# A change to a kernel

A Trainium2 kernel in raw Bass. Each change is traced through the code before it is run; then its result is given, and at the end why.

## The inputs

From the reference program:

~~~python
D_MODEL = 1024
BATCH = 1
SEQ = 256
DEPTH = 2
HEAD_DIM = 64
BRANCH_WIDTH = D_MODEL
N_BRANCH = 3
SSM_INNER = BRANCH_WIDTH
SSM_HEAD_DIM = 64
SSM_HEADS = SSM_INNER // SSM_HEAD_DIM
SSM_GROUPS = 4
SSM_HEADS_PER_GROUP = SSM_HEADS // SSM_GROUPS
SSM_STATE = 128
SSM_CONV_DIM = SSM_INNER + 2 * SSM_GROUPS * SSM_STATE
CONV_WIDTH = 4
SSD_CHUNK = 128
SWA_HEADS = BRANCH_WIDTH // HEAD_DIM
SWA_KV_HEADS = 4
SWA_GROUP = SWA_HEADS // SWA_KV_HEADS
SWA_WINDOW = 128
SWA_BLOCK = 128
FOX_HEADS = BRANCH_WIDTH // HEAD_DIM
FOX_BLOCK = 128
ROPE_THETA = 10000.0
NORM_EPS = 1e-6
IN_SIZES = (SSM_CONV_DIM, SSM_INNER, SSM_HEADS,
            SWA_HEADS * HEAD_DIM, SWA_KV_HEADS * HEAD_DIM, SWA_KV_HEADS * HEAD_DIM, BRANCH_WIDTH,
            FOX_HEADS * HEAD_DIM, FOX_HEADS * HEAD_DIM, FOX_HEADS * HEAD_DIM, FOX_HEADS, BRANCH_WIDTH,
            N_BRANCH * D_MODEL)
N_IN = sum(IN_SIZES)
CTX_LEN = 256
GRID_W = 64
N_Q_HEADS = 8
N_KV_HEADS = 2
WINDOW = 128
N_MOD = 6
def setup_inputs(seed=0):
    out = dict(first_inputs(seed))
    for name, value in second_inputs(seed + 1).items():
        if name != "x":
            out[name + "_2"] = value
    return out
def setup_inputs(seed=0):
    import zlib
    import numpy as np
    out = dict(_drawn_inputs(seed))
    spreads = {}
    factors = {'conv_b': 5.548,
     'sinks': 8.0,
     'ctx_2': 3.284,
     'norm_mix_2': 8.0,
     'norm_ffn_2': 6.566,
     'attn_sink_2': 8.0,
     'pool_scale_2': 8.0}
    for name, (base, spread) in spreads.items():
        noise = np.random.default_rng([zlib.crc32(name.encode()), seed]).standard_normal(out[name].shape)
        drawn = base * np.exp(spread * noise) if base else spread * noise
        out[name] = __import__('jax').numpy.asarray(drawn.astype(out[name].dtype))
    for name, factor in factors.items():
        out[name] = (out[name] * factor).astype(out[name].dtype)
    return out
~~~

## The kernel

This version passes the check below. Parts that the changes do not touch are left out, as marked.

~~~python
from contextlib import ExitStack
from dataclasses import dataclass
import numpy as np
import concourse.bass as bass
from concourse import mybir
F = mybir.dt.float32
R = mybir.dt.float32r
ACT = mybir.ActivationFunctionType
ALU = mybir.AluOpType
AX = mybir.AxisListType
NR = 7
NS = 5
CH = 2048
HF = 1024
# ... lines 15 to 48 left out
class Marks:
# ... lines 50 to 53 left out
    def up(self, sem, *events, by=1):
        n = self.now[sem] = self.now.get(sem, 0) + by
        if self.sems is None:
            for ev in events:
                self.table.setdefault(ev, {})[sem] = n
            return None, by
        return self.sems[sem], by
    def at(self, *event):
        return self.table[event] if self.sems else {}
    def was(self, *event):
        return self.table.get(event, {}) if self.sems else {}
    def last(self, sem):
        return {sem: self.now.get(sem, 0)}
# ... lines 67 to 69 left out
    def wait_ge(self, *points):
        for point in points:
            for sem, n in point.items():
                if n > self.seen.get(sem, 0) and self.marks.sems:
                    self.e.wait_ge(self.marks.sems[sem], n)
                    self.seen[sem] = n
# ... lines 76 to 80 left out
def by_stream(ap):
    return ap.rearrange("p (z t) -> p z t", t=256)
# ... lines 83 to 110 left out
class Order:
# ... lines 112 to 117 left out
        self.width, self.late, self.sums = {}, [], {}
    def add(self, kind, **k):
        self.units.append(Unit(kind, **k))
    def bank(self):
        self.ng += 1
        return self.ng - 1
# ... lines 124 to 169 left out
    def early_split(self, on="dve"):
        if self.late:
            self.add("split", i=self.late.pop(0) + NS, x=(on,))
# ... lines 173 to 193 left out
    def gemm(self, kind, l, c, fn, nkt, ncol, tw, urgent=False, x=(), then=None):
        i = self.chunk(nkt * ncol, fn)
        nm, per = ncol // 128, 512 // tw
        parts = [(m0, min(nm, m0 + per)) for m0 in range(0, nm, per)]
# ... lines 198 to 220 left out
        for kind, c, fn, ncol, x, then in parts:
# ... lines 222 to 269 left out
    def small(self, l):
# ... lines 271 to 292 left out
        self.add(kind, l=l, c=c, i=i, g=(self.bank(),))
# ... lines 294 to 321 left out
    def gated_proj(self, l, br, perm, split):
# ... lines 323 to 335 left out
        if split:
            self.add("msplit", l=l, c=0)
            self.add("msplit", l=l, c=1)
            if l == 1:
                self.side.append(self.context_norm())
        proj(2)
        if split:
            self.add("msplit", l=l, c=2)
# ... lines 344 to 354 stand in the diff
            self.add("cond")
        self.late_splits()
        self.small(l)
        for g in range(4):
            for off, kind in ((O_QC, "q"), (O_KC, "k"))[not g:]:
# ... lines 360 to 364 left out
        for n, c in enumerate((4, 6, 5, 7, 0, 1, 2, 3)):
# ... lines 366 to 401 left out
    def rope_then(self, l, c):
        def g():
            yield
            self.add("swap", l=l, c=c)
            yield
            self.add("rope2", l=l, c=c)
        self.side.append(g())
# ... lines 409 to 415 stand in the diff
        self.some_mods(fill[2])
# ... lines 417 to 426 stand in the diff
        for n, (k, j, z) in enumerate(items):
            self.add(k + "1", l=l, c=n, s=(self.sbank(),), x=(j, z))
            if n:
                k0, j0, z0 = items[n - 1]
# ... lines 431 to 445 left out
    def block2(self, l):
        last = l == L - 1
# ... lines 448 to 451 left out
        if last:
            self.need_mods(l, 1)
            self.add("s1", l=l, x=(1, t))
            self.early_split()
# ... lines 456 to 563 left out
    def between(self):
# ... lines 565 to 567 left out
        b = self.rstd(2, (2, 1, 0))
        squares = self.squares(3)
        for k in range(0, 8, 2):
            self.add("plain", l=2, c=k, g=b)
# ... lines 572 to 574 left out
        b = self.rstd(3, (0, 1, 0))
# ... lines 576 to 591 left out
        if vg:
            self.later("glu", l=l, c=pr, x=(m0, min(2, m0 + 512 // tw)))
        return ()
    def whole(self):
        self.sums[0] = ()
# ... lines 597 to 603 stand in the diff
        self.every = 0
        self.add("c3", l=0)
        self.block2(0)
        self.block2(1)
        self.side.append(self.plain(7))
        self.drain()
        return self
class Tiles:
    def __init__(self, T):
        A, B, RB = T["A"], T["B"], T["RB"]
        self.raw, self.hi, self.lo, self.X, self.V, self.C1, self.C2 = (T[k] for k in (
            "raw", "hi", "lo", "X", "V", "C1", "C2"))
        self.MT = T["MT"]
        self.SM, self.MOD, self.S1S, self.RS, self.SQA, self.NT, self.T1, self.ST, self.CF, self.INI = (
            T[k] for k in ("SM", "MOD", "S1S", "RS", "SQA", "NT", "T1", "ST", "CF", "INI"))
        self.gb, self.sb, self.d = T["gb"], T["sb"], T["d"]
        E = T["E"]
        self.CU, self.SP, self.COL = E[0:64, 0:256], E[0:64, 256:512], E[:, 512:768]
        self.C32 = T["C32"][:, :].rearrange("p (k c) -> p k c", k=8)
        self.cond = self.SM[:, 0:16].rearrange("p (k c) -> p k c", k=8)
# ... lines 624 to 657 left out
        self.S0 = [E[:, 512 * i:512 * i + 512] for i in range(3)] + [self.SQA[:, :]]
        self.PW = self.c2("poolw").rearrange("p (j l d) -> p j l d", j=2, l=2)
    def vec(self, n, i, k=1):
        return self.V[:, VEC[n][0] + i:VEC[n][0] + i + k]
    def c1(self, n, a=0, b=None):
# ... lines 663 to 673 left out
    def bank(self, u):
        return (self.gb[u.g[0] % 4], ("gfree", u.g[0])) if u.g else (self.sb[u.s[0] % 4], ("sfree", u.s[0]))
# ... lines 676 to 693 left out
    def ssm(self, g):
# ... lines 695 to 703 left out
        out["acc"] = [self.COL[:, 64 * c + 4 * g:64 * c + 4 * g + 4] for c in range(2)]
        out["ds"] = self.SM[:, 32 + 4 * (g % 2):36 + 4 * (g % 2)]
        return out
    def pair(self, n):
# ... lines 708 to 714 stand in the diff
    q, up, at, was = Queue(e, M), M.up, M.at, M.was
    rows = [(u, h) for u in units for h in range({"split": 1, "mod": 2}.get(u.kind, 0))]
    def load(j):
        if j >= len(rows):
            return
        if j >= NR:
            old, h = rows[j - NR]
            q.wait_ge(at("split", old.i) if old.kind == "split" else at("modmm", old.l, old.c, h))
        w = rows[j][0].x[0]
        e.dma_start(t.raw[j % NR][:, 0:w], t.d["W"][j, :, 0:w]).then_inc(*up(f"w{j % NR}", ("raw", j), by=16))
    for i in range(2):
        e.dma_start(t.X[:, 4 * i:4 * i + 4, 0, :], t.d["X"][:, 4 * i:4 * i + 4, 0, :]).then_inc(*up(f"x{i}", ("x", 0, i), by=16))
    e.dma_start(t.C1[:, 0:256], t.d["C1"][:, 0:256]).then_inc(*up("c1", ("c1",), by=16))
    e.dma_start(t.V[:, 0:NVF], t.d["V"][:, 0:NVF]).then_inc(*up("v", ("v",), by=16))
    for j in range(NR):
        load(j)
    e.dma_start(t.V[:, NVF:NV], t.d["V"][:, NVF:NV]).then_inc(*up("vrest", ("vrest",), by=16))
    e.dma_start(t.C1[:, 256:NC1], t.d["C1"][:, 256:NC1]).then_inc(*up("rest", ("rest",), by=16))
    for u in units:
        l, g = u.l, u.c
        if u.kind in ("split", "mod"):
            load(u.x[1] + NR)
        if u.kind == "mod":
            load(u.x[1] + 1 + NR)
        if u.kind == "small3":
            q.wait_ge(at("cu", l))
            e.dma_start(t.d["CU"][l], t.CU).then_inc(*up("cu", ("cuout", l), by=16))
        if u.kind == "fox_prep":
            q.wait_ge(at("cuout", l), was("bcread", l, g - 1), was("layer", l - 1))
            src = t.d["CU"][l][32 + 4 * g:36 + 4 * g, :].unsqueeze(0).to_broadcast([128, 4, 256])
            e.dma_start(t.BC, src).then_inc(*up("bc", ("bc", l, g), by=16))
        if u.kind == "ssm0":
            q.wait_ge(at("cuout", l), at("conv2", l), at("foxout", l), was("ssmmm", l, g - 2), was("ssmx", l, g - 2))
            src = t.d["CU"][l][4 * g:4 * g + 4, :].unsqueeze(0).to_broadcast([128, 4, 256])
            e.dma_start(t.ssm(g)["ab"], src).then_inc(*up(f"ab{g % 2}", ("ab", l, g), by=16))
        if u.kind == "ctx":
            e.dma_start(t.X[:, :, 1, :], t.d["X"][:, :, 1, :]).then_inc(*up("ctx", ("ctx",), by=16))
            e.dma_start(t.C2[:, :], t.d["C2"]).then_inc(*up("c2", ("c2",), by=16))
        if u.kind == "swap":
            q.wait_ge(at("roperaw", l, g), at("foxout", l))
            raw, n = t.T1[:, (g % 2) * 512:(g % 2) * 512 + 512].rearrange("p (m t) -> p m t", t=256), f"swap{g % 2}"
            D = t.QB[:, 2 * g:2 * g + 2, :] if g < 4 else t.KB[:, :, :]
            for a, b in ((0, 32), (32, 0), (64, 96), (96, 64)):
                e.dma_start(D[a:a + 32], raw[b:b + 32]).then_inc(*up(n, ("swapped", l, g), by=16))
        if u.kind == "swap2":
# ... lines 760 to 762 left out
            D = (t.K2 if w == "k" else t.Q2[:, m, :])[:, 0:256]
            for a, b in ((0, 32), (32, 0), (64, 96), (96, 64)):
                e.dma_start(D[a:a + 32], t.T1[b:b + 32, p * 256:p * 256 + 256]).then_inc(*up(n, ("swapped2", l, w, m), by=16))
        if u.kind == "c3":
# ... lines 767 to 781 stand in the diff
        return t.gb[u.g[j] % 4]
    def sbank(u, j=0):
        q.wait_ge(was("sfree", u.s[j] - 4))
        return t.sb[u.s[j] % 4]
    def bank(u):
        return gbank(u) if u.g else sbank(u)
    def taken(u, i, k, nkt, ncol, *events):
        events = events if k + 1 == nkt else ()
        if events or (k + 1) * ncol % HF == 0:
            i.then_inc(*up("pe", ("used", u.i + k * ncol // HF), *events))
    def chan(u, nkt, ncol, tw, xh, xl, point, *events, ks=None):
        b = gbank(u)
        for k in ks or range(nkt):
            q.wait_ge(point(k))
            hi, lo = weights(u, k, ncol)
            for j, m in enumerate(range(u.x[0], u.x[1])):
                o, w = b[:, j * tw:(j + 1) * tw], slice(m * 128, m * 128 + 128)
                o = by_stream(o) if len(xh(k).shape) == 3 else o
                mm(o, hi[:, w], xh(k), start=k == 0 and j == 0, stop=False)
                mm(o, hi[:, w], xl(k), start=False, stop=False)
                i = mm(o, lo[:, w], xh(k), start=False, stop=k == nkt - 1 and m == u.x[1] - 1)
            taken(u, i, k, nkt, ncol, ("mm", u.i, u.x[0]), *events)
    def toks(u, nkt, ncol, c0, nc, xh, xl, blocks, point, part, ks=None):
        b = gbank(u)
        for k in ks or range(nkt):
            q.wait_ge(point(k))
            hi, lo = weights(u, k, ncol)
            for j, tb in enumerate(blocks):
                o, w = b[:, j * nc:(j + 1) * nc], slice(c0, c0 + nc)
                mm(o, xh(k, tb), hi[:, w], start=k == 0 and j == 0, stop=False)
                mm(o, xl(k, tb), hi[:, w], start=False, stop=False)
                i = mm(o, xh(k, tb), lo[:, w], start=False, stop=k == nkt - 1 and tb == blocks[-1])
            taken(u, i, k, nkt, ncol, ("mm", u.i, part))
    def idle(b, t_, part):
        src = t.C32.rearrange("p k c -> p (k c)") if t_ == 0 and part == 0 else t.C1
        for _ in range(IDLE.get(t_, (0, 0, 0))[part]):
# ... lines 818 to 832 left out
        return (lambda k: t.H2[:, k, 0]), (lambda k: t.HL2[:, k, 0])
    def block(x):
        return lambda k, tb: x[:, k, tb // 2, tb % 2 * 128:tb % 2 * 128 + 128]
    def rstd(u):
        (n, z0), s, one = blocks_of(u.l), u.l, t.ones[:, 0:1]
# ... lines 838 to 846 stand in the diff
        for p, (point, src, o) in enumerate(parts):
            q.wait_ge(at(*point))
            for z in range(n):
                i = mm(b[:, z:z + 1], src[:, (o + z) * 128:(o + z) * 128 + 128], one, start=p == 0 and z == 0,
                       stop=p == len(parts) - 1 and z == n - 1)
        i.then_inc(*up("pe", ("ssq", s), *([("nt", *u.n[1])] if 0 < s < 8 else [])))
# ... lines 853 to 859 stand in the diff
    def mod(u):
        q.wait_ge(at("cond"))
        b = gbank(u)
        for h in range(2):
            r, k = u.x[1] + h, 2 * (u.c % 4) + h
            q.wait_ge(at("raw", r))
            for c in range(4):
                i = mm(b[32 * c:32 * c + 32, 0:256], t.C32[:, k, :], t.raw[r % NR][:, c * 256:c * 256 + 256], start=h == 0,
                       stop=h == 1)
            i.then_inc(*up("pe", ("modmm", u.l, u.c, h)))
    def mod2(u):
# ... lines 871 to 877 left out
    def small(u, ks):
        b = gbank(u)
        for k in ks:
            q.wait_ge(at("h", u.l, k))
            hi, lo = weights(u, k, 128)
            mm(b[:, 0:256], hi, hh(k), start=k == 0, stop=False)
            mm(b[:, 0:256], hi, hl(k), start=False, stop=False)
            i = mm(b[:, 0:256], lo, hh(k), start=False, stop=k == 7)
# ... lines 886 to 991 left out
    def half2(u, c):
        b, (xh, xl) = gbank(u), h2(512)
        w, o = slice(128 * c, 128 * c + 128), by_stream(b[:, :])
        for k in range(8):
            q.wait_ge(at("h", 3 + 2 * u.l, k))
            hi, lo = weights(u, k, 256)
# ... lines 998 to 1095 left out
    todo = dict(rstd=rstd, rstdb=rstdb, mod=mod, mod2=mod2, q=of_h, k=of_h, conv=of_h, rope=of_h, z=of_h, gate=lambda u: of_h(u, ("gatemm", u.l)),
# ... lines 1097 to 1100 left out
    led = dict(small=small, q=of_h, uf=uf, up=ffup, wout2=wout2)
    for u in units:
        if u.kind in todo and not u.led:
            todo[u.kind](u)
# ... lines 1105 to 1110 left out
def scalar(e, units, t, M):
    q, up, at, was = Queue(e, M), M.up, M.at, M.was
    act, vec = e.activation, t.vec
    def gbank(u, m0=None):
        q.wait_ge(at("mm", u.i, u.x[0] if m0 is None else m0))
        return t.gb[u.g[0] % 4]
# ... lines 1117 to 1119 left out
    act(t.INI[64:128, :], t.INI[64:128, :], ACT.Sqrt).then_inc(*up("act"))
    def cond(u):
        act(t.SM[:, 0:16], vec("cond", 0, 16), ACT.Silu).then_inc(*up("act", ("silu",)))
        q.wait_ge(at("silu"))
        act(t.C32[:, :, 0:2], t.cond, ACT.Copy).then_inc(*up("act", ("cond",)))
# ... lines 1125 to 1135 stand in the diff
        tw, c0 = (256, 256) if s == 8 else (256, 0) if s == 3 else (TW[s], 0)
        for k in u.x:
            if k == 6:
                act(t.INI[64:128, :], vec("small", 4)[64:128, :], ACT.Sqrt).then_inc(*up("act"))
            if k == 0:
                o = t.SQA[:, c0:c0 + tw]
                q.wait_ge(was("ssq", s - 1) if s < 8 else {})
            else:
                h, n = u.n[k % 2]
                o = t.NT[:, h * 512:h * 512 + tw]
                q.wait_ge(at("sqadd", s, k - 2) if k > 2 else was("nt", h, n - 1))
            if s == 8:
                q.wait_ge(at("ctx"))
                x = t.X[:, k, 1, :]
            else:
# ... lines 1151 to 1162 stand in the diff
            q.wait_ge(at("n1", u.l, c), was("layer", u.l - 1))
            act(t.HH[:, 2 * c:2 * c + 2, :], two(t.sb[u.s[0] % 4]), ACT.Copy).then_inc(
                *up("act", ("h1", u.l, c), ("h", u.l, 2 * c), ("h", u.l, 2 * c + 1)))
    def mod(u):
        l, (j, r) = u.l, divmod(u.c, 4)
        if r == 0:
            q.wait_ge(was("modt", *mod_before(l, j, 2)), at("modmm", l, u.c, 1))
            act(t.MT[mod_slot(l, j)][:, :], t.gb[u.g[0] % 4][:, 0:256], ACT.Copy).then_inc(
                *up("act", ("mt", l, u.c), ("gfree", u.g[0])))
    def qk(u):
        q.wait_ge(was("layer", u.l - 1))
        D = t.QC if u.kind == "q" else t.KC
        act(D[:, 2 * u.c:2 * u.c + 2, :], two(gbank(u)), ACT.Copy).then_inc(
            *up("act", (u.kind, u.l, u.c), ("gfree", u.g[0])))
    def vproj(u):
# ... lines 1178 to 1182 left out
        act(D[:, :, u.c * 256:u.c * 256 + 256], two(gbank(u, 0)), ACT.Copy).then_inc(
            *up("act", (u.kind, u.l, u.c), ("gfree", u.g[0])))
    def conv(u):
        b, l = gbank(u), u.l
        q.wait_ge(was("layer", l - 1))
        for m in range(2):
            k = 2 * u.c + m
            i = act(t.XC[:, k, :], b[:, m * 256:(m + 1) * 256], ACT.Identity, scale=vec("conv_w", (l * 4 + 3) * 16 + k),
                    bias=vec("conv_b", l * 16 + k))
# ... lines 1192 to 1196 left out
    def small1(u):
# ... lines 1198 to 1201 left out
        act(t.CF[0:64, :], vec("small", 2 + u.l)[0:64, :], ACT.Exp).then_inc(*up("act", ("cf", u.l)))
    def small2(u):
# ... lines 1204 to 1216 left out
    def turn(u):
        kind, l, g = u.x[0], u.l, u.c
        for j in (0, 2):
            q.wait_ge(at("turn", kind, l, g, j), was("pv", kind, l, g - 1))
            act(t.PT[:, :, 128 * j:128 * j + 128], t.sb[u.s[j] % 4][:, :].rearrange("p (h c) -> p h c", h=4), ACT.Copy).then_inc(
                *up("act", ("pt", kind, l, g, j), ("sfree", u.s[j])))
    def pv(u):
# ... lines 1224 to 1226 left out
        act(D[:, 2 * g:2 * g + 2, :], two(t.sb[u.s[0] % 4]), ACT.Copy).then_inc(
            *up("act", (kind + "out", l), ("sfree", u.s[0])))
    def ssm0(u):
        l, g, s, b = u.l, u.c, t.ssm(u.c), t.sb[u.s[0] % 4]
        q.wait_ge(at("cb", l, g), was("ssmmm", l, g - 2))
        act(s["cb"], two(b[:, 0:256]).rearrange("p m (c t) -> p (m c) t", c=2), ACT.Copy).then_inc(*up("act", ("cb1", l, g)))
        act(s["bt"], b[:, 256:384], ACT.Copy).then_inc(*up("act", ("cbout", l, g), ("sfree", u.s[0])))
# ... lines 1234 to 1245 left out
    def ssm3(u):
        q.wait_ge(at("state", u.l, u.c))
        act(t.ssm(u.c)["st"], t.sb[u.s[0] % 4][:, 0:256], ACT.Copy).then_inc(
# ... lines 1249 to 1259 left out
    def ysplit(u):
# ... lines 1261 to 1264 left out
        act(t.YH[:, 2 * c:2 * c + 2, :], y, ACT.Copy).then_inc(*up("act", ("yh", l, br, c), ("y", l, br, c)))
# ... lines 1266 to 1272 left out
    def gn_sum(u):
        l, c = u.l, u.c
        q.wait_ge(at("gsum", l, c), at("rope", l, 4), at("rope", l, 3))
        act(t.T1[:, c * 256:c * 256 + 256], t.gb[u.g[0] % 4][:, 0:256], ACT.Copy).then_inc(
            *up("act", ("gs", l, c), ("gfree", u.g[0])))
    def gn_sqrt(u):
        q.wait_ge(at("gs", u.l, 3))
        act(t.T1[:, 0:1024], t.T1[:, 0:1024], ACT.Sqrt, scale=1.0 / 256, bias=vec("small", 4)).then_inc(*up("act", ("gq", u.l)))
    def msplit(u):
        r = slice(2 * u.c, 2 * u.c + 2)
        q.wait_ge(at("mg", u.l, 1, u.c), at("gatemm", u.l))
        act(t.HH[:, r, :], t.MG[:, r, :], ACT.Copy).then_inc(*up("act", ("mh", u.l, u.c), ("m", u.l, u.c)))
    def rope(u):
# ... lines 1286 to 1288 left out
        act(t.T1[:, (c % 2) * 512:(c % 2) * 512 + 512], b[:, :], ACT.Copy).then_inc(
# ... lines 1290 to 1297 left out
    def uf(u):
        z = u.x[0]
        q.wait_ge(at("layer", 1) if u.l == 0 else at("downmm", 0, 5))
        act(t.UF[:, 2 * z:2 * z + 2, u.c * 256:u.c * 256 + 256], two(gbank(u)), ACT.Copy).then_inc(
            *up("act", ("ufout", u.l), ("gfree", u.g[0])))
    def mix2(u):
        kind, j, zz = u.x
        width, scale = (256 if u.l else 512, vec("pscale", u.l * 2 + j)) if kind == "pool" else (256, 1.0)
# ... lines 1306 to 1308 left out
        act(o, t.sb[u.s[0] % 4][:, 0:width], ACT.Copy, scale=scale).then_inc(*up("act", ("mixo", u.l, u.c), ("sfree", u.s[0])))
        q.wait_ge(at("mixo", u.l, u.c))
        slot, off = (4 + j, 0) if kind == "pool" else (6 + j, zz * 256)
        act(t.Y2[:, slot, off:off + width], o, ACT.Copy).then_inc(*up("act", ("mixh", u.l, u.c), ("y2", u.l, slot), ("nt", h, n)))
    def rope2(u, w, m, ps, D):
        n = 0 if w == "k" else m + 1
        q.wait_ge(at("gn", 1, 3))
        act(t.T1[:, n * 256:n * 256 + 256], ps[:, 0:256], ACT.Copy).then_inc(
            *up("act", ("roperaw2", u.l, w, m), ("gfree", u.g[0])))
        if ps.shape[1] == 512:
            act(D[:, 256:512], ps[:, 256:512], ACT.Copy).then_inc(*up("act", ("rope2", u.l, w, m), ("gfree", u.g[0])))
# ... lines 1320 to 1322 left out
    def v2(u):
        b = gbank(u, 1)
        q.wait_ge(at("n2l", 3 + 2 * u.l, 7))
        act(t.SS[3], b[:, :], ACT.Copy).then_inc(*up("act", ("v2c", u.l), ("gfree", u.g[0])))
    def v2t(u):
        q.wait_ge(at("v2t", u.l), at("downmm", 0, 5) if u.l else at("layer", 1))
        act(t.V2[:, :, :], t.sb[u.s[0] % 4][:, :].rearrange("p (b c) -> p b c", b=4), ACT.Copy).then_inc(
# ... lines 1330 to 1345 left out
    def pair3(u):
# ... lines 1347 to 1349 left out
        act(sl[0][:, 0:nk], t.sb[u.s[0] % 4][:, 0:nk], ACT.Copy).then_inc(*up("act", ("ppt", u.l, u.c, 0), ("sfree", u.s[0])))
    def pair4(u):
# ... lines 1352 to 1354 left out
        act(o, t.sb[u.s[0] % 4][:, 0:128], ACT.Copy).then_inc(*up("act", ("pairo", l, n), ("sfree", u.s[0])))
        q.wait_ge(at("pairo", l, n))
        off = z * 256 + qb * 128
        act(t.Y2[:, m, off:off + 128], o, ACT.Copy).then_inc(*up("act", ("pairh", l, n), ("y2", l, m)))
# ... lines 1359 to 1366 left out
    def msplit2(u):
        tw = 256 if u.l else 512
        q.wait_ge(at("mg2", u.l, 0, u.c), at("h2mm", u.l, 0))
        act(t.H2[:, u.c, 0:tw // 256], by_stream(t.M2[:, u.c, 0:tw]), ACT.Copy).then_inc(*up("act", ("m2h", u.l, u.c), ("m2", u.l, u.c), ("m2", u.l)))
    def ffup(u):
# ... lines 1372 to 1374 left out
        for j, m in enumerate(range(u.x[0], u.x[1])):
            q.wait_ge(was("fr", l, vg, pr - 2, m), at("m2", l))
            act(D[:, p2, m, 0:tw], b[:, j * tw:(j + 1) * tw], ACT.Copy,
                scale=vec("conv2", (l * 3 + 1) * 44 + vg * 22 + 2 * pr + m)).then_inc(*up("act", ("upa", l, pr, vg, m)))
    def glu(u):
        l, pr, tw = u.l, u.c, 256 if u.l else 512
        g, p2 = (pr + 1) // 2, (pr + 1) % 2
        for m in range(u.x[0], u.x[1]):
# ... lines 1383 to 1387 left out
            act(t.Y2[:, yi, 0:tw], V, ACT.Copy).then_inc(*up("act", ("gluh", l, pr, m), ("glu", l, g, yi), ("fr", l, 0, pr, m)))
    todo = dict(split=split, sq=sq, rstd=rstd, cond=cond, norm1=norm1, mod=mod, q=qk, k=qk, vc=vproj, vb=vproj, conv=conv, conv2=conv2,
                small1=small1, small2=small2, exp=exp, turn=turn, pv=pv, ssm0=ssm0, ssm1=ssm1, ssm1b=ssm1b, ssm1c=ssm1c, ssm3=ssm3, z=z, zsq=zsq, ysplit=ysplit,
                gate=gate, gn_sum=gn_sum, gn_sqrt=gn_sqrt, msplit=msplit, rope=rope, norm2=norm2, uf=uf, mix2=mix2, k2=k2, v2=v2, v2t=v2t,
                q2=q2, pair1=pair1, pair3=pair3, pair4=pair4, gate2=gate2, msplit2=msplit2, up=ffup, glu=glu)
    for u in units:
        if u.kind in todo:
            todo[u.kind](u)
def vector(e, units, t, M):
    q, up, at, was, last = Queue(e, M), M.up, M.at, M.was, lambda: M.last("dve")
    tt, stt, ts, vec = e.tensor_tensor, e.scalar_tensor_tensor, e.tensor_scalar, t.vec
    def done(i, *events):
        i.then_inc(*up("dve", *events))
# ... lines 1401 to 1406 stand in the diff
            s, r, w = u.i % NS, u.x[1] % NR, u.x[0]
            q.wait_ge(at("hi", u.i), was("used", u.i - NS))
            tt(t.lo[s][:, 0:w], t.raw[r][:, 0:w], t.hi[s][:, 0:w].bitcast(F), ALU.subtract).then_inc(*up("dve", ("split", u.i)))
# ... lines 1410 to 1423 stand in the diff
        for k in u.x:
            if 0 < k < (8 if s == 8 else 7):
                h, n = u.n[k % 2]
                q.wait_ge(at("sqa", s, k), at("sqa", s, 0), was("sqadd", s, k - 1))
                tt(acc, acc, t.NT[:, h * 512:h * 512 + tw], ALU.add).then_inc(*up("dve", ("sqadd", s, k), ("nt", h, n)))
    def rstd(u):
        n, z0 = blocks_of(u.l)
        rc = t.SM[:, 40 + z0:40 + z0 + n]
        q.wait_ge(at("rc", u.l))
        e.reciprocal(rc, rc).then_inc(*up("dve", ("rr", u.l)))
    def norm1(u):
        l, c = u.l, u.c
        if c < 4:
            rs, o = t.gb[u.g[0] % 4][:, 0:256], two(t.sb[u.s[0] % 4])
            q.wait_ge(at("rs", l), at("v"), was("sfree", u.s[0] - 4))
            for k in range(2):
                i = stt(out=o[:, k, :], in0=t.x1(2 * c + k), scalar=vec("norm_w", l * 8 + 2 * c + k), in1=rs, op0=ALU.mult,
                        op1=ALU.mult)
            i.then_inc(*up("dve", ("n1", l, c), ("gfree", u.g[0])))
        if c:
            r = slice(2 * c - 2, 2 * c)
            q.wait_ge(at("h1", l, c - 1), at("n1", l, c - 1), was("layer", l - 1))
            tt(t.HL[:, r, :], two(t.sb[u.s[1] % 4]), t.HH[:, r, :].bitcast(F), ALU.subtract).then_inc(
                *up("dve", ("h", l, 2 * c - 2), ("h", l, 2 * c - 1), ("sfree", u.s[1])))
    def plain(u):
        s, n = u.l, "fnorm" if u.l == 2 else "nfin"
        q.wait_ge(at("rs", s))
# ... lines 1451 to 1456 stand in the diff
            s = t.MT[mod_slot(l, j)][:, :]
            q.wait_ge(at("modmm", l, u.c, 1), at("mt", l, u.c - 1))
            tt(s, s, t.gb[u.g[0] % 4][:, 0:256], ALU.add).then_inc(*up("dve", ("mt", l, u.c), ("gfree", u.g[0])))
    def mod2(u):
# ... lines 1461 to 1463 left out
        bias = vec("b_mod", l * 48 + 8 * j, 8).rearrange("p (q m) -> p q m", q=4).unsqueeze(3).to_broadcast([128, 4, 2, 2])
        q.wait_ge(at("modt", l, j))
        tt(o, ps, bias, ALU.add).then_inc(*up("dve", ("mod", l, j), ("sfree", u.s[0])))
    def small(u):
        b, l = t.gb[u.g[0] % 4], u.l
        uu, w1 = t.T1[0:64, 0:256], t.T1[0:64, 256:512]
        q.wait_ge(at("mm", u.i, 0), at("vrest"), was("smallt", l - 1), was("smallc", l - 1), was("layer", l - 1))
        ts(uu, b[0:64, 0:256], vec("small", l)[0:64, :], vec("small", 5)[0:64, :], ALU.add, ALU.mult).then_inc(
            *up("dve", ("gfree", u.g[0])))
        q.wait_ge(last())
        stt(out=w1, in0=uu, scalar=-1.0, in1=uu, op0=ALU.mult, op1=ALU.min).then_inc(*up("dve", ("sma", l)))
    def small2(u):
# ... lines 1476 to 1480 left out
        ts(w3, w2, 1.0, None, ALU.subtract).then_inc(*up("dve"))
# ... lines 1482 to 1488 left out
        tt(w1, w1, w3, ALU.mult).then_inc(*up("dve"))
        q.wait_ge(last())
        e.tensor_copy(w3, msk).then_inc(*up("dve", ("smb", u.l)))
    def small3(u):
        uu, w1, w2, w3 = (t.T1[0:64, i * 256:(i + 1) * 256] for i in range(4))
        on, ini = t.ones[0:64, :], t.INI[0:64, :]
# ... lines 1495 to 1497 left out
        tt(w2, w2, w1, ALU.mult).then_inc(*up("dve"))
# ... lines 1499 to 1501 left out
        ts(w1, t.SP, t.CF[0:64, :], vec("small", 7)[0:64, :], ALU.mult, ALU.mult).then_inc(*up("dve"))
        q.wait_ge(last())
        e.tensor_tensor_scan(out=t.CU[:, 0:128], data0=on, data1=w1[:, 0:128], initial=0.0, op0=ALU.mult, op1=ALU.add).then_inc(
            *up("dve"))
        q.wait_ge(last())
        tt(ini, t.CU[:, 127:128], vec("small", 6)[0:64, :], ALU.mult).then_inc(*up("dve"))
# ... lines 1508 to 1510 left out
    def small4(u):
        q.wait_ge(at("smallt", u.l), was("ssmout", u.l - 1, 3))
        e.tensor_copy(t.COL, t.gb[u.g[0] % 4][:, 0:256]).then_inc(*up("dve", ("smallc", u.l), ("gfree", u.g[0])))
    def eighth_max(out, in0, in1, least, mx):
        return e.tensor_tensor_reduce(out=out, in0=in0, in1=in1, scale=0.125, scalar=least, op0=ALU.add, op1=ALU.max, accum_out=mx)
    def scores(u):
# ... lines 1517 to 1536 left out
        if kind == "swa":
# ... lines 1538 to 1540 left out
            tt(es.rearrange("p (a b) -> p a b", a=2), sk, m3, ALU.subtract).then_inc(*up("dve"))
        q.wait_ge(last())
        ts(nm, mx, -1.0, None, ALU.mult).then_inc(*up("dve", ("nm", kind, l, g)))
    def probs(u):
# ... lines 1545 to 1552 left out
        tt(t0, t0, bc(ri[:, 0:4], 128), ALU.mult).then_inc(*up("dve", ("probs", kind, l, g, 0)))
        tt(t1, t1, bc(ri[:, 4:8], 256), ALU.mult).then_inc(*up("dve", ("probs", kind, l, g, 1)))
# ... lines 1555 to 1566 left out
    def ssm1(u):
        l, g, s = u.l, u.c, t.ssm(u.c)
        q.wait_ge(at("ab", l, g))
        tt(s["ds"], s["ab"][:, :, 127], s["acc"][0], ALU.subtract).then_inc(*up("dve"))
# ... lines 1571 to 1581 left out
    def ssm2(u):
        l, g, s = u.l, u.c, t.ssm(u.c)
        q.wait_ge(at("dse", l, g), at("xd", l, g))
        tt(s["XS"], s["XD"][:, 0], bc(s["ds"], 64), ALU.mult).then_inc(*up("dve", ("ssmx", l, g)))
# ... lines 1586 to 1609 left out
    def z(u):
# ... lines 1611 to 1613 left out
        tt(y, y, t.zh(c % 2), ALU.mult).then_inc(*up("dve", ("zy", l, br, c), *((("nt", h, n),) if br else ())))
    def ysplit(u):
# ... lines 1616 to 1619 left out
        tt(t.YL[:, r, :], y, t.YH[:, r, :].bitcast(F), ALU.subtract).then_inc(*up("dve", ("y", l, br, c)))
    def gn(u):
        l, c = u.l, u.c
        rs = t.T1[:, c * 256:c * 256 + 256]
        q.wait_ge(at("gq", l))
        e.reciprocal(rs, rs).then_inc(*up("dve"))
# ... lines 1626 to 1630 left out
    def proj(u):
# ... lines 1632 to 1634 left out
        if br == 2:
            q.wait_ge(at("y", l, 2, 3))
            tt(mg, ps, G, ALU.mult).then_inc(*up("dve", ("mg", l, br, c), ("gread", l, br, c), ("gfree", u.g[0])))
        else:
            tt(G, ps, G, ALU.mult).then_inc(*up("dve", ("gfree", u.g[0])))
            q.wait_ge(last())
            tt(mg, mg, G, ALU.add).then_inc(*up("dve", ("mg", l, br, c), ("gread", l, br, c)))
    def msplit(u):
        r = slice(2 * u.c, 2 * u.c + 2)
        q.wait_ge(at("mh", u.l, u.c))
        tt(t.HL[:, r, :], t.MG[:, r, :], t.HH[:, r, :].bitcast(F), ALU.subtract).then_inc(*up("dve", ("m", u.l, u.c)))
    def rope2(u):
        l, c = u.l, u.c
        D = t.QB[:, 2 * c:2 * c + 2, :] if c < 4 else t.KB[:, :, :]
        raw = t.T1[:, (c % 2) * 512:(c % 2) * 512 + 512].rearrange("p (m t) -> p m t", t=256)
        cs, sn = (t.c1("rope1", 256 * i, 256 * i + 256).unsqueeze(1).to_broadcast([128, 2, 256]) for i in range(2))
        q.wait_ge(at("swapped", l, c), at("rest"))
        tt(D, D, sn, ALU.mult).then_inc(*up("dve"))
        tt(raw, raw, cs, ALU.mult).then_inc(*up("dve"))
        q.wait_ge(last())
        tt(D, D, raw, ALU.add).then_inc(*up("dve", ("rope", l, c)))
    def wout(u):
# ... lines 1657 to 1660 left out
        tt(x, two(t.gb[u.g[0] % 4])[:, 0:m1 - m0], x, ALU.add).then_inc(
            *up("dve", *(("x", l + 1, 2 * c + m) for m in range(m0, m1)), ("gfree", u.g[0])))
    def s1(u):
# ... lines 1664 to 1666 left out
        q.wait_ge(*(at("mod", l, i) for i in range(j + 1)), was("h", s - 1, 7))
        ts(o, src, 1.0, None, ALU.add).then_inc(*up("dve"))
        q.wait_ge(last())
        tt(o, o, bc(vec("nmix" if j == 1 else "nffn", l * 8, 8), 2), ALU.mult).then_inc(*up("dve", ("s1", s)))
    def norm2(u):
        s, (l, j, z0, nz) = u.l, t.norm_of(u.l)
        b, free = t.bank(u)
        q.wait_ge(at("rs", s), at(*t.room_of(s)), at("s1", 3 if s == 8 else s))
        def low(k):
            for z in range(nz):
                q.wait_ge(at("n2h", s, k, z))
                stt(out=t.HL2[:, k, z0 + z], in0=t.SS[k % 4][:, z * 256:z * 256 + 256], scalar=t.modv(l, j, k, z0 + z),
                    in1=t.H2[:, k, z0 + z].bitcast(F), op0=ALU.add, op1=ALU.subtract).then_inc(
                    *up("dve", ("n2l", s, k), ("h", s, k)))
        for k in u.x:
# ... lines 1682 to 1685 left out
            for z in range(nz):
                i = 2 * k + z0 + z
                stt(out=t.SS[k % 4][:, z * 256:z * 256 + 256], in0=t.X[:, k, z0 + z], scalar=t.S1S[:, i:i + 1],
                    in1=b[:, z * 256:z * 256 + 256], op0=ALU.mult, op1=ALU.mult).then_inc(*up("dve", ("n2a", s, k, z), free))
# ... lines 1690 to 1696 left out
    def mix2(u):
# ... lines 1698 to 1702 left out
        tt(t.YL2[:, slot, off:off + width], t.NT[:, h * 512:h * 512 + width], t.Y2[:, slot, off:off + width].bitcast(F),
           ALU.subtract).then_inc(*up("dve", ("y2", u.l, slot), ("nt", h, n), ("mixl", u.l)))
    def rope2b(u):
# ... lines 1706 to 1708 left out
        raw = t.T1[:, n * 256:n * 256 + 256]
        q.wait_ge(at("swapped2", l, w, m))
        tt(D, D, t.c2("rope2", 256, 512), ALU.mult).then_inc(*up("dve"))
        tt(raw, raw, t.c2("rope2", 0, 256), ALU.mult).then_inc(*up("dve"))
        q.wait_ge(last())
        tt(D, D, raw, ALU.add).then_inc(*up("dve", ("rope2", l, w, m), ("r2", l, n)))
    def pair0(u):
# ... lines 1716 to 1730 left out
        ts(nm, mx, -1.0, None, ALU.mult).then_inc(*up("dve", ("pnm", l, n)))
    def pair2(u):
# ... lines 1733 to 1740 left out
        for gg in range(2):
            S = sl[gg][:, 0:nk]
            ts(S, S, ri[:, gg:gg + 1], None, ALU.mult).then_inc(*up("dve", ("pprob", l, n, gg)))
# ... lines 1744 to 1748 left out
    def pair4(u):
# ... lines 1750 to 1752 left out
        tt(t.YL2[:, m, off:off + 128], t.NT[:, (n % 2) * 128:(n % 2) * 128 + 128], t.Y2[:, m, off:off + 128].bitcast(F),
           ALU.subtract).then_inc(*up("dve", ("pairl", l, n), ("y2", l, m)))
    def proj2(u):
# ... lines 1756 to 1758 left out
        for j, m in enumerate(range(u.x[0], u.x[1])):
            ps, mg, g = b[:, j * tw:(j + 1) * tw], t.M2[:, 2 * c + m, 0:tw], t.G2[:, m, 0:tw]
            q.wait_ge(at("gt", l, bi, c, m))
            if bi == 1:
                q.wait_ge(at("mix1mm", l))
                tt(mg, ps, g, ALU.mult).then_inc(
                    *up("dve", ("mg2", l, bi, 2 * c + m), ("g2read", l, bi, c, m), ("gfree", u.g[0])))
            else:
                tt(g, ps, g, ALU.mult).then_inc(*up("dve", ("gfree", u.g[0])))
                q.wait_ge(last())
                tt(mg, mg, g, ALU.add).then_inc(*up("dve", ("mg2", l, bi, 2 * c + m), ("g2read", l, bi, c, m)))
    def msplit2(u):
# ... lines 1771 to 1773 left out
        tt(t.HL2[:, u.c, z], by_stream(t.M2[:, u.c, 0:tw]), t.H2[:, u.c, z].bitcast(F), ALU.subtract).then_inc(
            *up("dve", ("m2", u.l, u.c), ("m2", u.l)))
    def xadd(u, s, j, k, ps):
        for z in range(1 if u.l else 2):
            x = t.X[:, k, z, :]
            stt(out=x, in0=ps[:, z * 256:z * 256 + 256], scalar=t.modv(u.l, j, k, z), in1=x, op0=ALU.mult, op1=ALU.add).then_inc(
                *up("dve", ("x", s, k), ("gfree", u.g[0])))
    def wout2(u):
        tw = 256 if u.l else 512
        q.wait_ge(at("mm", u.i, u.x[0]), at("mod", u.l, 2))
        for j, m in enumerate(range(u.x[0], u.x[1])):
            xadd(u, 4 + 2 * u.l, 2, 2 * u.c + m, t.gb[u.g[0] % 4][:, j * tw:(j + 1) * tw])
    def down(u):
        tw = 256 if u.l else 512
        q.wait_ge(at("mm", u.i, u.x[0]), at("mod", u.l, 5))
        for j, m in enumerate(range(u.x[0], u.x[1])):
            k = u.c % 2 * 4 + m
            q.wait_ge(was("xw", u.l, u.c // 2 - 1, k))
            xadd(u, 5 + 2 * u.l, 5, k, t.gb[u.g[0] % 4][:, j * tw:(j + 1) * tw])
    def ffup(u):
        l, pr, vg, tw = u.l, u.c, u.x[2], 256 if u.l else 512
        D, p2, b = (t.VT, t.GT)[vg], (pr + 1) % 2, t.gb[u.g[0] % 4]
        ms = list(enumerate(range(u.x[0], u.x[1])))
        def side(j, m, w):
            cw = vec("conv2", (l * 3 + w) * 44 + vg * 22 + 2 * pr + m)
# ... lines 1799 to 1801 left out
            return stt(out=o[:, :, r], in0=ps[:, :, s], scalar=cw, in1=o[:, :, r], op0=ALU.mult, op1=ALU.add)
# ... lines 1803 to 1808 left out
    def glu(u):
        l, pr, tw = u.l, u.c, 256 if u.l else 512
        g, p2 = (pr + 1) // 2, (pr + 1) % 2
        for m in range(u.x[0], u.x[1]):
            yi = (g % 2) * 4 + 2 * p2 + m
            G, V = t.GT[:, p2, m, 0:tw], t.VT[:, p2, m, 0:tw]
            q.wait_ge(at("glus", l, pr, m), at("upd", l, pr, 0, m))
            tt(V, V, G, ALU.mult).then_inc(*up("dve", ("gluv", l, pr, m), ("fr", l, 1, pr, m)))
# ... lines 1817 to 1823 stand in the diff
                wout2=wout2, down=down, up=ffup, glu=glu)
    for u in units:
        if u.kind in todo:
            todo[u.kind](u)
def gpsimd(e, units, t, M):
    q, up, at, was = Queue(e, M), M.up, M.at, M.was
    tt = e.tensor_tensor
    def keep(x, pattern, mult, fill):
        return e.affine_select(out=x, in_=x, compare_op=ALU.is_ge, fill=fill, base=0, pattern=pattern, channel_multiplier=mult)
# ... lines 1833 to 1838 stand in the diff
        l, g = u.l, u.c
        t0, t1, _ = t.attn("fox", l, g)
        cq = [t.COL[:, z * 64 + 32 + 4 * g:z * 64 + 36 + 4 * g] for z in range(2)]
        q.wait_ge(at("bc", l, g), at("smallc", l), was("turned", "fox", l, g - 2), was("layer", l - 1))
        tt(t0, bc(cq[0], 128), t.BC[:, :, 0:128], ALU.subtract).then_inc(*up("pool", ("fa", l, g)))
        tt(t1, bc(cq[1], 256), t.BC[:, :, :], ALU.subtract).then_inc(*up("pool", ("fb", l, g), ("bcread", l, g)))
# ... lines 1845 to 1851 left out
    def ssm2(u):
        l, g, s = u.l, u.c, t.ssm(u.c)
        q.wait_ge(at("ce0", l, g), at("conv2", l))
        tt(s["ce"], s["ce"], t.XC[:, 12 + g, 128:256].unsqueeze(1).to_broadcast([128, 4, 128]), ALU.mult).then_inc(
            *up("pool", ("ce", l, g)))
    todo = dict(split=split, fox_prep=fox_prep, ssm0=ssm0, ssm2=ssm2)
    for u in units:
        if u.kind in todo:
            todo[u.kind](u)
ENGINES = (("sync", sync), ("tensor", tensor), ("vector", vector), ("scalar", scalar), ("gpsimd", gpsimd))
def plan():
    o = Order().whole()
    units, rows = [], []
    for u in o.units:
        if u.kind == "split":
# ... lines 1867 to 1882 left out
        T["raw"] = [sb(f"raw{i}", [128, HF]) for i in range(NR)]
        T["hi"] = [sb(f"hi{i}", [128, HF], R) for i in range(NS)]
        T["lo"] = [sb(f"lo{i}", [128, HF], R) for i in range(NS)]
        T["X"] = sb("X", [128, 8, 2, 256])
# ... lines 1887 to 1920 left out
def constants():
    f = np.float32
    c1 = np.zeros((128, NC1), f)
# ... lines 1924 to 1957 left out
    for g, w in enumerate((2, 4, 8, 16)):
        lo, hi = np.clip(t - w // 2, 0, 256), np.clip(t - w // 2 + w, 0, 256)
# ... lines 1960 to 1976 left out
def kernel(**inputs):
# ... lines 1978 to 2021 left out
    c1, c2, c3 = constants()
# ... lines 2023 to 2035 left out
~~~

## The check

Each version is built for the chip and then run in the instruction-level simulator with its race detector on. The run must end, and the outputs must be finite and agree with the reference within bounds. A version can fail by a data race, a semaphore race, a deadlock, NaN or inf, wrong values, a read of memory that it has not written, or a refusal by the build. The simulator fills memory that was never written with NaN and refuses most reads of bytes that still belong to an earlier tile.

## Change 1, to the kernel above

~~~diff
--- before.py
+++ after.py
@@ -344,11 +344,9 @@
         proj(3)
     def layer1(self, l):
         b = self.rstd(l, (2, 1, 1) if l else (0, 0, 0))
-        if l == 0:
-            self.early_split("pool")
         for c in range(4):
             self.add("norm1", l=l, c=c, g=b, s=(self.sbank(), self.ns - 2 if c else None))
-            if l == 0 and c == 1:
+            if l == 0 and c < 2:
                 self.early_split("pool")
         self.add("norm1", l=l, c=4, s=(None, self.ns - 1))
         if l == 0:
@@ -409,7 +407,10 @@
         return ()
     def rstd(self, t, fill):
         self.some_mods(fill[0])
-        self.add("rstd", l=t, g=(self.bank(),), n=self.sums[t])
+        g = (self.bank(),)
+        if t == 0:
+            self.early_split("pool")
+        self.add("rstd", l=t, g=g, n=self.sums[t])
         self.some_mods(fill[1])
         b = (self.bank(),)
         self.add("rstdb", l=t, g=b)
@@ -417,10 +418,9 @@
         return b
     def plain(self, t):
         b = self.rstd(t, (2, 1, 0))
-        for k in range(0, 8, 2):
-            self.add("plain", l=t, c=k, g=b)
-            if t == 7:
-                self.add("store", c=k)
+        for k, n in ((0, 4), (4, 2), (6, 2)):
+            self.add("ends", l=t, c=k, g=b, x=(n,))
+            self.add("store", c=k, x=(n,))
             yield
     def mixes(self, l, nz):
         items = [("pool", j, 0) for j in range(2)] + [("four", j, z) for j in range(2) for z in range(nz)]
@@ -597,7 +597,6 @@
         self.add("sq", l=0, x=tuple(range(8)))
         for i in range(NS):
             self.late.append(i - NS)
-        self.early_split("pool")
         self.every = 12
         self.layer1(0)
         self.layer1(1)
@@ -708,7 +707,7 @@
         base = self.ST[:, (n % 4) * 16:(n % 4) * 16 + 16]
         return [self.SS[(2 * n + gg) % 8] for gg in range(2)], [base[:, 2 * i:2 * i + 2] for i in range(5)]
 TW = (256, 256, 256, 256, 512, 512, 256, 256, 256)
-IDLE = {0: (11, 2, 5), 1: (0, 0, 4), 4: (0, 0, 4), 5: (0, 0, 5), 6: (2, 3, 4)}
+IDLE = {0: (7, 2, 5), 1: (0, 0, 4), 4: (0, 0, 4), 5: (0, 0, 5), 6: (2, 3, 4)}
 def blocks_of(s):
     return TW[s] // 128, 2 if s == 8 else 0
 def sync(e, units, t, M):
@@ -767,15 +766,15 @@
             q.wait_ge(at("layer", 1) if l == 0 else at("m2", 0))
             e.dma_start(t.a(5120, 2560), t.d["C3"]).then_inc(*up("c3", ("c3", l), by=16))
         if u.kind == "store":
-            q.wait_ge(at("x", 8, g + 1))
-            e.dma_start(t.d["out"][:, g:g + 2, :], t.X[:, g:g + 2, 0, :]).then_inc(*up("out", ("out",), by=16))
+            q.wait_ge(at("x", 8, g))
+            e.dma_start(t.d["out"][:, g:g + u.x[0], :], t.X[:, g:g + u.x[0], 0, :]).then_inc(*up("out", ("out",), by=16))
     q.wait_ge(at("out"), at("cuout", 1))
 def tensor(e, units, t, M):
     q, up, at, was = Queue(e, M), M.up, M.at, M.was
     mm = e.matmul
     def weights(u, k, ncol):
         n, o = u.i + k * ncol // HF, k * ncol % HF
-        q.wait_ge(at("split", n))
+        q.wait_ge(at("piece", n) if n < 2 and o + ncol <= 512 else at("split", n))
         return t.hi[n % NS][:, o:o + ncol], t.lo[n % NS][:, o:o + ncol]
     def gbank(u, j=0):
         q.wait_ge(was("gfree", u.g[j] - 4))
@@ -838,9 +837,15 @@
         q.wait_ge(at("c1") if s else at("c32"))
         b = bank(u)
         idle(b, s, 0)
-        q.wait_ge(at("c1"))
         if s == 0:
-            parts = [(("sqadd", 0, 7), t.S0[1], 0)]
+            for p, i in enumerate((1, 3)):
+                q.wait_ge(at("sqadd", 0, i))
+                for k in range(2):
+                    for z in range(2):
+                        i_ = mm(b[:, z:z + 1], t.S0[i][:, k * 256 + z * 128:k * 256 + z * 128 + 128], t.SM[:, 16:17],
+                                start=p + k + z == 0, stop=p == 1 and k == 1 and z == 1)
+            i_.then_inc(*up("pe", ("ssq", 0)))
+            return
         else:
             h = t.NT[:, 512:512 + n * 128]
             parts = [(("sqadd", s, 7 if s == 8 else 6), t.SQA, z0)] + ([(("sqa", s, 7), h, 0)] if s < 8 else [])
@@ -853,7 +858,7 @@
     def rstdb(u):
         (n, z0), b = blocks_of(u.l), bank(u)
         idle(b, u.l, 1)
-        q.wait_ge(at("rr", u.l))
+        q.wait_ge(at("rr", u.l), at("c1"))
         for z in range(n):
             i = e.transpose(b[:, z * 128:z * 128 + 128], t.SM[:, 40 + z0 + z:41 + z0 + z].to_broadcast([128, 128]), t.ident)
         i.then_inc(*up("pe", ("rs", u.l)))
@@ -1125,11 +1130,16 @@
     def split(u):
         s, r, w = u.i % NS, u.x[1] % NR, u.x[0]
         q.wait_ge(at("raw", u.x[1]), was("used", u.i - NS))
+        if u.i < 2:
+            act(t.hi[s][:, 0:512], t.raw[r][:, 0:512], ACT.Copy).then_inc(*up("act", ("hipiece", u.i), ("piece", u.i)))
+            if u.i:
+                act(t.hi[s][:, 512:w], t.raw[r][:, 512:w], ACT.Copy).then_inc(*up("act", ("hi", u.i), ("split", u.i)))
+            return
         act(t.hi[s][:, 0:w], t.raw[r][:, 0:w], ACT.Copy).then_inc(*up("act", ("hi", u.i), ("split", u.i)))
     def sq(u):
         s = u.l
         if s == 0:
-            for i in (0, 2, 3):
+            for i in (0, 2):
                 q.wait_ge(at("x", 0, i // 2))
                 act(by_stream(t.S0[i]), t.X[:, 2 * i:2 * i + 2, 0, :], ACT.Square).then_inc(*up("act", ("sqa", 0, i)))
             return
@@ -1151,12 +1161,17 @@
                 q.wait_ge(at("x", s, k))
                 x = t.x2(k, tw)
             act(o, x, ACT.Square).then_inc(*up("act", ("sqa", s, k)))
+            if s == 7:
+                q.wait_ge(at("sqa", s, k))
+                act(x, x, ACT.Copy, scale=vec("nfin", k)).then_inc(*up("act", ("xn", k)))
     def rstd(u):
         n, z0 = blocks_of(u.l)
         b, free = t.bank(u)
         rc = t.SM[:, 40 + z0:40 + z0 + n]
         q.wait_ge(at("ssq", u.l), was("rs", u.l - 1) if u.l < 8 else {}, at("v"))
         act(rc, b[:, 0:n], ACT.Sqrt, scale=1.0 / 1024, bias=vec("small", 4)).then_inc(*up("act", ("rc", u.l), free))
+        if u.l == 0:
+            act(t.hi[0][:, 512:HF], t.raw[0][:, 512:HF], ACT.Copy).then_inc(*up("act", ("hi", 0), ("split", 0)))
     def norm1(u):
         c = u.c
         if c < 4:
@@ -1401,6 +1416,7 @@
     def two(b):
         return b[:, :].rearrange("p (m t) -> p m t", t=256)
     e.memset(t.INI[64:128, :], 0.0).then_inc(*up("dve"))
+    e.memset(t.SM[:, 16:17], 1.0).then_inc(*up("dve"))
     e.memset(t.C32[:, :, :], 0.0).then_inc(*up("dve", ("c32",)))
     def split(u):
         if u.x[2] == "dve":
@@ -1410,14 +1426,12 @@
     def sq(u):
         s = u.l
         if s == 0:
-            s1, x = t.S0[1], t.X[:, 2:4, 0, :]
-            q.wait_ge(at("x", 0, 0))
-            tt(by_stream(s1), x, x, ALU.mult).then_inc(*up("dve"))
-            for i in (0, 2, 3):
-                q.wait_ge(last(), at("sqa", 0, i))
-                tt(s1, s1, t.S0[i], ALU.add).then_inc(*up("dve"))
-            q.wait_ge(last())
-            tt(s1[:, 0:256], s1[:, 0:256], s1[:, 256:512], ALU.add).then_inc(*up("dve", ("sqadd", 0, 7)))
+            for i in (1, 3):
+                o, x = t.S0[i], t.X[:, 2 * i:2 * i + 2, 0, :]
+                q.wait_ge(at("x", 0, i // 2))
+                tt(by_stream(o), x, x, ALU.mult).then_inc(*up("dve"))
+                q.wait_ge(last(), at("sqa", 0, i - 1))
+                tt(o, o, t.S0[i - 1], ALU.add).then_inc(*up("dve", ("sqadd", 0, i)))
             return
         tw, c0 = (256, 256) if s == 8 else (256, 0) if s == 3 else (TW[s], 0)
         acc = t.SQA[:, c0:c0 + tw]
@@ -1451,6 +1465,11 @@
         for k in (u.c, u.c + 1):
             stt(out=t.x1(k), in0=t.x1(k), scalar=vec(n, k), in1=t.gb[u.g[0] % 4][:, 0:256], op0=ALU.mult, op1=ALU.mult).then_inc(
                 *up("dve", ("x", s + 1, k), ("gfree", u.g[0])))
+    def ends(u):
+        x = t.X[:, u.c:u.c + u.x[0], 0, :]
+        q.wait_ge(at("rs", 7), at("xn", u.c + u.x[0] - 1))
+        tt(x, x, t.gb[u.g[0] % 4][:, 0:256].unsqueeze(1).to_broadcast([128, u.x[0], 256]), ALU.mult).then_inc(
+            *up("dve", ("x", 8, u.c)))
     def mod(u):
         l, (j, r) = u.l, divmod(u.c, 4)
         if r:
@@ -1817,7 +1836,7 @@
             q.wait_ge(at("gluh", l, pr, m))
             tt(t.YL2[:, yi, 0:tw], V, t.Y2[:, yi, 0:tw].bitcast(F), ALU.subtract).then_inc(
                 *up("dve", ("glu", l, g, yi), ("fr", l, 0, pr, m)))
-    todo = dict(split=split, sq=sq, rstd=rstd, norm1=norm1, plain=plain, mod=mod, mod2=mod2, small=small, small2=small2, small3=small3,
+    todo = dict(split=split, sq=sq, rstd=rstd, norm1=norm1, plain=plain, ends=ends, mod=mod, mod2=mod2, small=small, small2=small2, small3=small3,
                 small4=small4, scores=scores, probs=probs, turn=turn, ssm0=ssm0, ssm1=ssm1, ssm1b=ssm1b, ssm2=ssm2, ssm4=ssm4, convd=convd, z=z,
                 ysplit=ysplit, gn=gn, proj=proj, msplit=msplit, rope2=rope2, wout=wout, s1=s1, norm2=norm2, pool1=mix1, four1=mix1,
                 mix2=mix2, rope2b=rope2b, pair0=pair0, pair2=pair2, pair3=pair3, pair4=pair4, proj2=proj2, msplit2=msplit2,
@@ -1833,6 +1852,14 @@
     def split(u):
         if u.x[2] == "pool":
             s, r, w = u.i % NS, u.x[1] % NR, u.x[0]
+            if u.i < 2:
+                q.wait_ge(at("hipiece", u.i))
+                tt(t.lo[s][:, 0:512], t.raw[r][:, 0:512], t.hi[s][:, 0:512].bitcast(F), ALU.subtract).then_inc(
+                    *up("pool", ("piece", u.i)))
+                q.wait_ge(at("hi", u.i))
+                tt(t.lo[s][:, 512:w], t.raw[r][:, 512:w], t.hi[s][:, 512:w].bitcast(F), ALU.subtract).then_inc(
+                    *up("pool", ("split", u.i)))
+                return
             q.wait_ge(at("hi", u.i), was("used", u.i - NS))
             tt(t.lo[s][:, 0:w], t.raw[r][:, 0:w], t.hi[s][:, 0:w].bitcast(F), ALU.subtract).then_inc(*up("pool", ("split", u.i)))
     def fox_prep(u):
~~~

### Trace

1. The diff, in order:
- `layer1` and `rstd`: move the early pool splits. Split 0 now sits between `sq` and `rstd`, split 1 after `norm1` c=0, and split 2 after c=1.
- `plain`: emits `ends` with (0,4), (4,2), (6,2), plus `store` of the same widths.
- `whole`: drops one `early_split`.
- `IDLE[0]`: (11,2,5) becomes (7,2,5).
- sync `store`: waits `("x", 8, g)` and copies `u.x[0]` slabs.
- tensor `weights`: may wait on `("piece", n)` for chunks 0 and 1.
- tensor `rstd`: loses the unconditional `c1` wait; stream 0 uses S0[1], S0[3] and `SM[:, 16:17]`.
- tensor `rstdb`: `at("c1")` joins the `rr` wait.
- scalar `split`, `rstd`: halves of hi[0] and hi[1].
- scalar `sq`: stream 0 drops i=3; stream 7 scales X in place by `nfin`.
- vector: memset of SM column 16, new stream-0 `sq`, new `ends`.
- gpsimd `split`: lo[0] and lo[1] in halves.

2. Split order. `late` is [-5..-1], so `i=self.late.pop(0) + NS` gives 0, 1, 2 in that order, each on "pool". For chunk 0, ScalarE writes hi[0][:, 0:512] under `hipiece`, then at the end of its `rstd` writes columns 512 to 1023 under `("hi", 0)`. GpSimd waits `hipiece` 0, then `("hi", 0)`. Could this deadlock? ScalarE's `rstd` waits `ssq` 0, which needs only x, `sqa` and `c32`, none of which comes from GpSimd. No cycle forms.

3. Weights. `at("piece", n) if n < 2 and o + ncol <= 512` with ncol=256 takes the piece for k=0, 1, 4 and 5 (o=0,256) and the split for k=2, 3, 6 and 7. The event table holds one count per semaphore, so `("piece", 0)` covers both the act and the pool increment, and `("split", 0)` likewise. The raw[0] reload waits `("split", 0)`, after both last reads. These are closed by the events.

4. Stream-0 squares. ScalarE writes S0[0] (X 0:2) and S0[2] (X 4:6). VectorE writes S0[1] from X 2:4 after `("x",0,0)`, and S0[3], which is SQA, from X 6:8 after `("x",0,1)`. It then waits `last()` and `("sqa", 0, i - 1)` and adds. S0[1]+S0[3] therefore hold all eight slabs. The columns are k*256+z*128, matching `by_stream`. The eight matmuls sum p=0,1 and k=0,1 into b column z.

5. Accumulation flags: only p=k=z=0 has start. Column 1's first matmul then finds its bit clear and overwrites, since the Trainium skill's PSUM page says the first matmul clears the bits of the whole bank. The values come out right, and `("ssq", 0)` is raised on the last matmul.

6. New operand `t.SM[:, 16:17]`: who writes it before the read? VectorE's `e.memset(t.SM[:, 16:17], 1.0)` is incremented before the C32 memset, which carries `("c32",)`. TensorE's `rstd` waits `at("c32")` for s=0. That count is the third dve increment, so SM column 16 is included. `cond` uses columns 0:16, `ds` 32:40 and `rc` 40 up, so the printed users do not overlap it.

7. The removed wait. The old tensor `rstd` did `q.wait_ge(at("c1") if s else at("c32"))`, then `idle(b, s, 0)`, then `q.wait_ge(at("c1"))`. For s=0 the second line was TensorE's first wait on C1. Now stream 0 waits c32, the bank, `("sqadd",0,1)` and `("sqadd",0,3)`, and returns. Does anything read C1 before the new wait?

8. Next TensorE unit: `rstdb` with u.l=0. Between them the program adds `some_mods(fill[1])`, with fill (0,0,0) for l=0, so no mods; split units are not TensorE work. Its lines run `(n, z0), b = blocks_of(u.l), bank(u)`, then `idle(b, u.l, 1)`, then `q.wait_ge(at("rr", u.l), at("c1"))`. The idle call comes before the wait.

9. Inside `idle`, t_=0 and part=1: `src = ... C32 ... if t_ == 0 and part == 0 else t.C1`. The condition is false, so src is C1. `IDLE.get(0)[1]` is 2, so two matmuls are issued on it. The loop body is left out; src is chosen there as the matmul operand, and nothing printed suggests a wait inside it. The C32 choice for part 0 exists because C1 has not been waited for at that point.

10. Does another wait order the C1 load with those two matmuls? sync issues x0, x1, then `t.C1[:, 0:256]` with semaphore c1. `sqadd` transitively covers x0 and x1 only. Queue order does not help: those loads were issued earlier, and the Trainium skill's DMA page says DMAs through the same engine or queue are not ordered with each other. `bank(u)` waits gfree of bank 1-4, which is nothing. ScalarE's `rstd` waits `v`, not `c1`, and TensorE has not yet waited `rr` either. The printed TensorE prologue holds no C1 wait. The load writing C1[:, 0:256] and the two idle reads are thus unordered.

11. Would the read see unwritten bytes? The c1 load is small (128 KiB) and is queued just behind 1 MiB of X. The squares and eight matmuls follow the X arrival, so the bytes have probably landed. The garbage, if any, goes to b and is overwritten by the transposes. The missing ordering stands whichever way the timing falls.

12. Remaining places. Stream 7: ScalarE scales X in place after `("sqa", 7, k)`, and `("xn", k)` precedes `ends`, which waits `("xn", u.c+n-1)` and `("rs", 7)`. One PSUM input and one SBUF input are legal on VectorE. Stores cover 0:4, 4:6 and 6:8 under `("x", 8, 0/4/6)`, which match. `ends` raises no `gfree`; `plain(7)` is the last side work in `whole`, so no printed unit claims that bank afterwards.

13. Weighing: splits, sums and the final normalisation hold. One fault is met early and on every schedule: the two stream-0 part-1 idle matmuls read C1 with no wait on its load. The forecast is that the race detector reports it. An unwritten read is the second possibility, if the load is late.

Verdict before the run: it fails with a data race (chance of passing: 9 in 100).

### Result

The version failed with a data race.

~~~text
RaceCondition: Single-core race (core 0)
READ(t_C1) without proper synchronization with prior op WRITE(t_C1) that updates s_c1 to 16, but this READ only waited on s_c1 >= 0. The prior op is SDMA packets on HWDGE queue of SP (qSPDynamicHW) engines 0,1,2,3,4,5,6,7,8,9,10,11,12,13,14,15 (#2 on engine 0).
Prior Instruction I-55 :  SP DMACopy out=[dt.float32@t_C1_set:[[1152, 128], [1, 256]]] in=[dt.float32@in_C1_set:[[1152, 128], [1, 256]]] queue=qSPDynamicHW mode=Copy oob_is_err=True cce_op=AluOpType.bypass single_packet=False ant_dge_precooked=True  update:S[s_c1]+=16
Current Instruction I-1909 :  PE Matmult out=[dt.float32@ps1_set:[[512, 128], [1, 256]]] in=[dt.float32@t_C1_set:[[1152, 128], [1, 256]], dt.float32@t_C1_set:[[1152, 128], [1, 128]]] start_tensor_calc=True stop_tensor_calc=True tile_size=(128, 128) tile_position=(0, 0) 
~~~

## Trying a fix

Step 10 found it: PE Matmult I-1909 is an `idle` read of `t_C1` by stream 0 at `s_c1 >= 0`, while SP load I-55 raises `s_c1` to 16. The repair must put `at("c1")` before `idle(b, u.l, 1)`.

~~~diff
--- before.py
+++ after.py
@@ -858,6 +858,7 @@
     def rstdb(u):
         (n, z0), b = blocks_of(u.l), bank(u)
+        q.wait_ge(at("c1"))
         idle(b, u.l, 1)
-        q.wait_ge(at("rr", u.l), at("c1"))
+        q.wait_ge(at("rr", u.l))
         for z in range(n):
             i = e.transpose(b[:, z * 128:z * 128 + 128], t.SM[:, 40 + z0 + z:41 + z0 + z].to_broadcast([128, 128]), t.ident)
~~~

TensorE then waits for the full 16 on `c1` before its first printed read of C1, and the transposes that read `t.ident` follow in the same queue. The load needs nothing from TensorE, so no cycle forms, and the squares still run without C1. The remaining risk is a second fault that this early race hid, such as a left-out user of SM column 16 or the in-place scaling of stream 7; the printed lines show none. Chance of passing: 86 in 100.

The patched version passed the check.

The pass confirms that the wait orders the two part-1 matmuls behind the C1 load; it was not run on a chip. That `t.ident`, which the forecast counts as covered, lies in C1 is a guess at left-out lines. The patch cures the fault and keeps the rest of the change. The "must" before the patch is too strong: `idle` could be mended instead, by taking C32 for part 1 of stream 0, which was not run.

## Why change 1 failed

A wait puts no read that comes before it in its engine's program behind the load it waits for. Before the change, the `q.wait_ge(at("c1"))` in TensorE's `rstd` for stream 0 came ahead of the next unit, so `rstdb` needed no wait of its own before its idle matmuls. The change removed that wait and put `at("c1")` after `idle(b, u.l, 1)`, so those matmuls read C1 with nothing to order them behind its load.

The Trainium skill's DMA page gives the rest: only the full completion count shows that the data has landed. On a chip the load and the reads are unordered too, but the results should not suffer: the two transposes overwrite all 256 columns that an idle matmul writes.

The trace in hindsight. The forecast was right, by the right cause. Steps 7 to 10 decided it. The count of 2 and the 128 KiB (128 × 256 × 4 bytes) recount correctly.

Step 7 miscounts in "the second line": of the three lines it quotes, the C1 wait for stream 0 is the third, after `idle(b, s, 0)`. Steps 9 and 10 rested on the left-out loop body; the message settles that C1 is a matmul operand and that no wait covers it. Step 12's remark that no printed unit claims that bank afterwards leaves the left-out lines open. The patched version keeps the split, sum and `ends` code and passes, so those doubts close for the simulator.

To carry over. When a wait is moved later, check that another wait orders every access it guarded between the old place and the new, including filler matmuls whose result is thrown away.
